# A change to a kernel

A Trainium2 kernel in raw Bass. Each change is traced through the code before it is run; then its result is given, and at the end why.

## The inputs

From the reference program:

~~~python
D_MODEL = 1024
BATCH = 1
SEQ = 256
DEPTH = 1
DEC_BATCH = 1
DEC_SEQ = 1024
PAST_LEN = 256
GRID_W = 64
EPS = 1e-6
D_FOURIER = 256
N_FOURIER_GROUPS = 4
D_FOURIER_GROUP = D_FOURIER // N_FOURIER_GROUPS
D_CONV = 256
CONV_WIDTH = 31
D_MLSTM = 512
N_HEADS_M = 4
HEAD_DIM_M = D_MLSTM // N_HEADS_M
N_DIRS = 2
CHUNK = 128
N_GATES = 2 * N_DIRS * N_HEADS_M
D_MIX = D_FOURIER + D_CONV + D_MLSTM
D_IN_PROJ = D_FOURIER + 2 * D_CONV + 4 * D_MLSTM + N_GATES
N_EXPERTS = 16
N_EXPERT_GROUPS = 4
EXPERTS_PER_GROUP = N_EXPERTS // N_EXPERT_GROUPS
TOP_K = 2
D_EXPERT = 256
N_MOD = 6
kernel_name = 'hybrid_fnet_conformer_mlstm_moe_diffusion_step'
~~~

The reference program's inputs, by name, type and shape:

~~~text
x_prompt: float32 [1, 256, 1024]
x_sample: float32 [1, 1024, 1024]
state_C: float32 [1, 1, 2, 4, 128, 128]
state_n: float32 [1, 1, 2, 4, 128]
state_m: float32 [1, 1, 2, 4]
c: float32 [1, 1024]
c_ctx: float32 [1024]
w_ada: float32 [1, 1024, 6144]
b_ada: float32 [1, 6144]
norm1_g: float32 [1, 1024]
norm2_g: float32 [1, 1024]
w_in: float32 [1, 1024, 2832]
w_fnet: float32 [1, 256, 256]
w_dw: float32 [1, 31, 256]
b_dw: float32 [1, 256]
conv_ln_g: float32 [1, 256]
conv_ln_b: float32 [1, 256]
w_pw: float32 [1, 256, 256]
b_gate: float32 [1, 16]
g_mh: float32 [1, 512]
w_out: float32 [1, 1024, 1024]
w_router: float32 [1024, 16]
b_router: float32 [16]
w_exp_gate: float32 [1, 16, 1024, 256]
w_exp_up: float32 [1, 16, 1024, 256]
w_exp_down: float32 [1, 16, 256, 1024]
final_g: float32 [1024]
~~~

## The kernel

This version passes the check below. Parts that the changes do not touch are left out, as marked.

~~~python
import numpy as np
import concourse.bass as bass
from concourse import mybir
from contextlib import ExitStack
F32 = mybir.dt.float32
F32R = mybir.dt.float32r
I32 = mybir.dt.int32
BF16 = mybir.dt.bfloat16
U32 = mybir.dt.uint32
ALU = mybir.AluOpType
ACT = mybir.ActivationFunctionType
AX = mybir.AxisListType
P = 128
D = 1024
KD = D // P
TP, TS = 256, 1024
T = TP + TS
NT = T // P
PT_TILES = TP // P
HT = T // 2
HTILES = NT // 2
GW = HT // 2
NH, HD = 4, 128
NE, NGRP, EPG = 16, 4, 4
FE = 256
# ... lines 26 to 28 left out
NCH = 23
XA, CA, GT, QQ, KK, OO = 0, 2, 4, 6, 10, 14
NSLOT = 18
NADA = 48
ADA_FIRST = 16
ROWG = 36
NBLK = 36
SK = 3
WARM = 3
HK = 4
MORE = 4
# ... lines 40 to 46 stand in the diff
NROWS1 = C_WDW + 2 * TAPS
def program(nc, a, o):
# ... lines 49 to 62 left out
    RA = sbuf("RA", [P, 8 * T])
    RS = sbuf("RS", [P, 4 * D])
    with nc.sbuf_tensor("slot_parts", [P, NSLOT * T], F32R) as slot_parts:
        aTl = slot_parts[:, 19 * D:19 * D + 2 * FE].rearrange("p (b j t) -> p b j t", b=2, j=2)
    RB = sbuf("RB", [P, NSLOT * T])
# ... lines 68 to 74 left out
    RC = sbuf("RC", [P, NT * NH * (HD + 1)])
# ... lines 76 to 78 left out
    RW = sbuf("RW", [P, 4 * D])
    RE = sbuf("RE", [P, 3 * T])
# ... lines 81 to 92 left out
    gvec = sbuf("gvec", [ROWG, 3])
# ... lines 94 to 110 left out
    def xtile(t):
        h, i = divmod(t, HTILES)
        base = (h * NSLOT + (10 if h == 0 else 0)) * HT + i * D
        return RB[:, base:base + D]
    def xntile(t):
        h, i = divmod(t, HTILES)
# ... lines 117 to 126 stand in the diff
    poscol = RB[:, posb + 512:posb + 1024]
    SPAN0 = HT - TP
    HEAD = SPAN0 - PAD
    va = HTILES * NH * (HD + 1)
    uhead = RC[:, va:va + 2 * (PAD + SPAN0)].rearrange("p (j t) -> p j t", j=2)
    ub = (NSLOT + OO) * HT
    urest = RB[:, ub:ub + 2 * (3 * PAD + HT)].rearrange("p (j t) -> p j t", j=2)
    psum = ctx.enter_context(nc.psum_tensor("psum", [P, 8, 512], F32))
# ... lines 135 to 189 left out
    def wout(k):
        reg = RS if k < 4 else RC
# ... lines 192 to 195 left out
    rb = (NSLOT + 10) * HT
    ga1 = RB[:, rb:rb + 2 * D].rearrange("p (s c) -> p s c", s=2)
    ga2 = RB[:, rb + 2 * D:rb + 4 * D].rearrange("p (s c) -> p s c", s=2)
    fg = RB[:, rb + 4 * D:rb + 5 * D]
    NX = 2
# ... lines 201 to 208 stand in the diff
    NTAB = 37 + NE + NE + P
# ... lines 210 to 217 left out
    idxS = maskb[:, 0:NBLK].bitcast(U32)
    idxsc = sbuf("idxsc", [P, 2, 1], U32)
    wslot, ofprompt = maskf[:, 0:NBLK], maskf[:, NBLK:2 * NBLK]
    idxU = maskb[:, NBLK:2 * NBLK + 1].bitcast(U32)
    idxc = sbuf("idxc", [P, 2, 1], U32)
    eidI = sbuf("eidI", [P, NBLK], I32)
    offI = sbuf("offI", [P, NBLK], I32)
    endI = sbuf("endI", [P, NE], I32)
# ... lines 226 to 232 stand in the diff
    xT = RW[:, 2 * D:4 * D].rearrange("p (b k t) -> p b k t", b=2, k=KD)
    mb = 3 * WE
    act_g = RB[:, mb:mb + 2 * FE].rearrange("p (b f) -> p b f", b=2)
    act_a = RB[:, mb + 2 * FE:mb + 4 * FE].rearrange("p (b f) -> p b f", b=2)
    assert mb + 4 * FE <= 19 * D and 19 * D + 2 * FE <= rb + 2 * D
    G_U = SK * 2 * FE
    D_U = KD * 2 * FE
    SPLIT0 = 2 * NCH + HK + NT - 1 + 2 + NT - MORE
# ... lines 241 to 264 left out
    lg_ps = sem("lg_ps")
    lpart_ps = sem("lpart_ps")
# ... lines 267 to 271 left out
    tok_ps = sem("tok_ps")
    route_ok = sem("route_ok")
    w_full = sem("w_full")
# ... lines 275 to 288 left out
    idxs_ok = sem("idxs_ok")
# ... lines 290 to 297 left out
    pos_in = sem("pos_in")
# ... lines 299 to 301 left out
    cols_ps = sem("cols_ps")
# ... lines 303 to 305 left out
    ada_used = sem("ada_used")
    pos_rows = sem("pos_rows")
    mod_ok = sem("mod_ok")
# ... lines 309 to 394 left out
        last = n == NU - 1
# ... lines 396 to 399 left out
    xs_dram = nc.dram_tensor("xs_scratch", (TS, D), F32, kind="Internal").ap()
# ... lines 401 to 403 left out
    VBANK = ((4, 5, 6, 7, 0), (4, 5, 6, 7, 2))
# ... lines 405 to 415 left out
    GBANK = (0, 1, 2, 3)
# ... lines 417 to 423 left out
    def scratch(n, r=0):
        reg = (RE, RS, RC)[r]
# ... lines 426 to 431 left out
    wsum, eidf, blk0, third = scratch(NT), scratch(NBLK), scratch(NBLK), scratch(NBLK)
    BATCH = NT - 3
# ... lines 434 to 464 left out
    def _(sp):
        for t in range(HTILES):
            src = a["x_prompt"][t * P:(t + 1) * P] if t < PT_TILES else a["x_sample"][(t - PT_TILES) * P:(t - PT_TILES + 1) * P]
            sp.dma_start(xtile(t), src).then_inc(x_in[t], 16)
# ... lines 469 to 473 left out
        for h in range(2):
            n0 = h * NCH
            def load_proj(n, r, c, free):
                sp.wait_ge(wlo_ok, free)
                src = a["w_in"][c] if isinstance(c, int) else a["w_in"][bass.ds(c, 1)].rearrange("a p k n -> (a p) k n")
                sp.dma_start(raw[:, r], src).then_inc(raw_full[r], 16)
            def load_ada(i, r, used):
                sp.wait_ge(ada_used, used)
                src = a["w_ada"][bass.ds(i, 1)].rearrange("a p k n -> (a p) k n")
# ... lines 483 to 489 stand in the diff
                load_proj(n0, n0 % 2, 0, n0 - 1)
                first = 1
# ... lines 492 to 498 stand in the diff
                        row = (t - PT_TILES) * (P // GRID_W) + g
# ... lines 500 to 531 left out
        sp.wait_ge(ada_used, NADA)
        sp.dma_start(RA[0:2, fa:fa + Q4 + 1 + P + 1], a["ctsx"]).then_inc(raw_full[1], 16)
# ... lines 534 to 541 left out
        for q in range(2):
            for n, p0 in ((ROWS64, 64), (ROWS96, 96)):
                src = a["b_ada64"] if p0 == 64 else a["b_ada96"]
                sp.dma_start(RA[p0 + q:p0 + q + 1, bada0:bada0 + n], src.rearrange("(a n) -> a n", a=1)).then_inc(pos_in, 16)
# ... lines 546 to 551 left out
        sp.dma_start(wr[:, :, :], a["w_router"]).then_inc(tab_in, 16)
# ... lines 553 to 582 left out
        def load_x(t):
            src = a["x_prompt"][t * P:(t + 1) * P] if t < PT_TILES else xs_dram[(t - PT_TILES) * P:(t - PT_TILES + 1) * P]
            sp.dma_start(xr[:, t % NX], src).then_inc(x_in[t], 16)
        def store_h2(t):
# ... lines 587 to 592 stand in the diff
            if t + NX < NT:
                sp.wait_ge(x1_ok, 2 * (t + 1))
# ... lines 595 to 618 stand in the diff
            e = sp.value_load(listI[0:1, n], min_val=0, max_val=NE - 1)
            return a["w_exp"][bass.ds(e, 1)].rearrange("a p n -> (a p) n")
        load_expert(2, listed(slice(2, 3)), 16 * WPART * 2)
        with sp.Fori(1, NE // 3) as i:
            for r in range(3):
                done = sp.value_load(endI[0:1, bass.ds(i * 3 + (r - 3), 1)], min_val=1, max_val=NBLK)
                src = listed(bass.ds(i * 3 + r, 1))
                sp.wait_ge(w_full, i * (48 * WPART) + 16 * WPART * r)
                sp.wait_ge(gu_ps, done)
                sp.wait_ge(wlo_ok, done * 3 + SPLIT0)
                load_expert(r, src, None)
        done = sp.value_load(endI[0:1, NE - 4:NE - 3], min_val=1, max_val=NBLK)
        src = listed(slice(NE - 1, NE))
        sp.wait_ge(gu_ps, done)
        sp.wait_ge(wlo_ok, done * 3 + SPLIT0)
# ... lines 634 to 640 stand in the diff
        sp.wait_ge(onehot, 4 + LATE)
        sp.wait_ge(added, pairs * 32 + 16 * (3 - LATE))
# ... lines 643 to 651 left out
    def _(gp):
        nc.gpsimd.memset(ident[:, :], 0.0).then_inc(ident_ok, 1)
        gp.wait_ge(ident_ok, 1)
        gp.affine_select(out=ident[:, :], in_=ident[:, :], compare_op=ALU.not_equal, fill=1.0, base=0,
                         pattern=[[-1, P]], channel_multiplier=1).then_inc(ident_ok, 1)
        nc.gpsimd.memset(mhalf[:, :], -0.5).then_inc(ident_ok, 1)
        nc.gpsimd.memset(ones1[:, :], 1.0).then_inc(ident_ok, 1)
        nc.gpsimd.memset(RC[:, 4 * D:5 * D], 0.0).then_inc(ident_ok, 1)
# ... lines 660 to 663 left out
        gp.wait_ge(const_ok, 3)
        gp.affine_select(out=maskf[:, :], in_=maskf[:, :], compare_op=ALU.is_ge, fill=NEG, base=0,
                         pattern=[[1, P]], channel_multiplier=-1).then_inc(const_ok, 1)
        gp.affine_select(out=maskb[:, :], in_=maskb[:, :], compare_op=ALU.is_ge, fill=NEG, base=0,
                         pattern=[[-1, P]], channel_multiplier=1).then_inc(const_ok, 1)
        gp.wait_ge(ident_ok, 4)
        for t in range(NT):
            gp.wait_ge(ss_ok, t + 1)
            nc.gpsimd.tensor_scalar(ss[:, 1, t:t + 1], ss[:, 0, t:t + 1], 1.0 / D, EPS, ALU.mult, ALU.add)\
                .then_inc(rstd_ok, 1)
            gp.wait_ge(rstd_ok, 2 * t + 1)
# ... lines 675 to 679 left out
        def head_rms(q):
            t = DONE[q][1]
            gp.wait_ge(hsq_ok, NH * (q + 1))
            nc.gpsimd.tensor_scalar(hss[:, 1, t], hss[:, 0, t], 1.0 / HD, EPS, ALU.mult, ALU.add).then_inc(hrs_ok, 1)
            gp.wait_ge(hrs_ok, 2 * q + 1)
            nc.gpsimd.tensor_tensor(hss[:, 2, t], hss[:, 1, t], mhalf[:, 0:NH], ALU.pow).then_inc(hrs_ok, 1)
        gp.wait_ge(ada_ev, KD + NADA - ADA_FIRST)
        gp.wait_ge(pos_in, 48 + 64)
        gp.wait_ge(cen_ok, 4)
        for p0, n in ((64, ROWS64), (96, ROWS96)):
            rows = RE[p0:p0 + 2, 0:n]
            nc.gpsimd.tensor_tensor(rows, rows, RA[p0:p0 + 2, bada0:bada0 + n], ALU.add).then_inc(mrow_ok, 1)
        gp.wait_ge(mrow_ok, 2)
        gp.wait_ge(zero_out, 16)
        nc.gpsimd.memset(vaug[:, :, :, HD], 1.0).then_inc(ones_ok, 1)
        gp.wait_ge(gtr_ps, 4)
        gp.wait_ge(mrow_out, 48)
        nc.gpsimd.memset(Cst[:, 0:2], 0.0).then_inc(ones_ok, 1)
        for n, (c, d, t) in enumerate(UNITS):
            gp.wait_ge(den_ok, 3 * (n + 1))
            if n == 0:
                gp.wait_ge(fn_ok, JOINED)
            nc.gpsimd.tensor_tensor(Hd[:, d, t].rearrange("p (h e) -> p h e", h=NH), numb[:, :, 0:HD],
                                    dens[:, 2, :].unsqueeze(2).broadcast_to([P, NH, HD]), ALU.mult).then_inc(h_ok, 1)
            for q in due(n, 0):
                gp.wait_ge(h_ok, n + 1)
# ... lines 706 to 708 left out
        gp.wait_ge(var_ps, 2)
        nc.gpsimd.memset(onesd[:, :], 1.0).then_inc(const_ok, 1)
        gp.wait_ge(conv, 2 * TAPS)
        nc.gpsimd.memset(upper, 1.0).then_inc(tab_ok, 1)
        gp.wait_ge(tab_ok, 1)
        gp.affine_select(out=upper, in_=upper, compare_op=ALU.is_ge, fill=0.0, base=-1,
                         pattern=[[1, P]], channel_multiplier=-1).then_inc(tab_ok, 1)
        def root(n, col):
            gp.wait_ge(ss_ok, n)
            nc.gpsimd.tensor_scalar(ss[:, 1, col:col + 1], ss[:, 0, col:col + 1], 1.0 / D, EPS, ALU.mult, ALU.add).then_inc(rstd_ok, 1)
            gp.wait_ge(rstd_ok, 2 * n - 1)
# ... lines 720 to 725 left out
        gp.wait_ge(route_ok, 2)
        for b in range(2):
            gp.wait_ge(h2_out[b], STORED)
        for r in range(2):
            nc.gpsimd.tensor_copy(idxc[:, r], idxU[:, r:r + 1]).then_inc(idx_ok, 1)
        for r in range(2):
            gp.wait_ge(idx_ok, r + 1)
            fetch(r)
        gp.wait_ge(xg_full[0], 16)
        nc.gpsimd.tensor_copy(idxc[:, 0], idxU[:, 2:3]).then_inc(idx_ok, 1)
        def add_rows(r, n, following):
            gp.wait_ge(yb_ok, n + 2)
            if not isinstance(n, int) or n > 0:
                gp.wait_ge(added, n * 16)
            gp.wait_ge(idxs_ok, n + 1)
# ... lines 741 to 749 stand in the diff
            gp.wait_ge(xg_full[1 - j], i * 16 + 16 * (j + 1))
            col = i * 2 + (3 + j)
            nc.gpsimd.tensor_copy(idxc[:, 1 - j], idxU[:, col:col + 1] if isinstance(col, int) else idxU[:, bass.ds(col, 1)])\
              .then_inc(idx_ok, 1)
# ... lines 754 to 759 stand in the diff
        with gp.Fori(0, pairs) as i:
# ... lines 761 to 763 left out
        for j in range(3 - LATE):
            add_rows(j % 2, pairs * 2 + (2 + j), bass.ds(pairs * 2 + (3 + j), 1))
        for t in range(NT):
            root(2 * NT + t + 1, t)
# ... lines 768 to 774 stand in the diff
                return
            for b in range(2):
                act.wait_ge(h2tr_ps, NT + b)
                nc.scalar.activation(cols[:, b], psum[:, 4 + b, :], ACT.Copy).then_inc(h2T_ok, 1)
        def logits_part(t):
            act.wait_ge(lpart_ps, t + 1)
            nc.scalar.activation(part[t % 2][:, :], psum[:, 6 if t < BATCH else 7, 256:256 + P], ACT.Copy).then_inc(lpart_ok, 1)
# ... lines 782 to 793 left out
        act.dma_start(rows1[:, :], a["rows1"]).then_inc(rows_in, 16)
# ... lines 795 to 801 stand in the diff
            act.dma_start(xs_dram[p0:p0 + P, :], xtile(t)).then_inc(xs_out, 16)
# ... lines 803 to 808 left out
        def first_rows(k):
            act.wait_ge(ada_used, 2 * (k + 1))
            rows = row1[:, 2 * k * P:2 * (k + 1) * P]
            nc.scalar.activation(rows, psum[:, 2 + k % 2, 0:2 * P], ACT.Copy).then_inc(ada_ev, 1)
# ... lines 813 to 818 left out
        def ada_part(j, used):
            act.wait_ge(ada_used, used)
# ... lines 821 to 824 left out
        def evac_half(h):
# ... lines 826 to 834 stand in the diff
                    act.wait_ge(hT_ok, 2 * (g - 1))
                for b, (c0, c1) in enumerate(((0, TP), (TP, HT))):
# ... lines 837 to 839 left out
        def evac_chunk(n1, bank, dst):
            act.wait_ge(cm_ps, n1)
            nc.scalar.activation(dst, psum[:, bank:bank + 2, 0:GW], ACT.Copy).then_inc(cm_ev, 1)
# ... lines 843 to 854 left out
        for h in range(2):
            n0 = h * NCH
            evac_half(h)
            if h == 0:
# ... lines 859 to 862 left out
                act.dma_start(acc_dram[T:T + P], RC[:, 4 * D:5 * D]).then_inc(zero_out, 16)
# ... lines 864 to 866 left out
            if h == 0:
                act.wait_ge(pos_in, 48)
            bank = 2 * (n0 % 2)
            cols = slice(h * HT, (h + 1) * HT)
            nc.scalar.activation(LI[:, cols].rearrange("p (g t) -> p g t", g=2), psum[0:ROWG, bank:bank + 2, 0:GW],
                                 ACT.Identity, bias=gvec[:, 0:1]).then_inc(gates_ev, 1)
            nc.scalar.activation(LF[:, cols].rearrange("p (g t) -> p g t", g=2),
                                 psum[64:64 + ROWG, bank:bank + 2, 0:GW], ACT.Copy).then_inc(cm_ev, 1)
# ... lines 875 to 900 left out
            nc.scalar.activation(PT[:, h, GT:GT + 2], PT[:, h, GT:GT + 2], ACT.Sigmoid).then_inc(gt_sig, 1)
            if h == 0:
                act.wait_ge(xs_out, 16 * (HTILES - PT_TILES))
# ... lines 904 to 921 left out
            for i in range(HTILES):
                if i < HTILES - 1:
                    act.wait_ge(vtok_ps, h * (HTILES - 1) + i + 1)
# ... lines 925 to 951 left out
        def gate_columns(q):
            act.wait_ge(gtr_ps, q + 1)
            src = psum[:, GBANK[q], 0:NT * ROWG].rearrange("p (t r) -> p t r", r=ROWG)
# ... lines 955 to 1033 left out
        def mix_high(t):
            h, cols = tile_cols(t)
            act.wait_ge(half_ps, t if t <= MORE else t + 1)
            nc.scalar.activation(mixp[:, 0], PT[:, h, 0:HK, cols], ACT.Copy).then_inc(whi_ok, 1)
        def heads_high(t):
            h, cols = tile_cols(t)
            if t == MORE:
                act.wait_ge(mod_ok, 2 * KD + 2)
# ... lines 1042 to 1045 left out
            nc.scalar.activation(headp[:, t % 2, 0], PT[:, h, QQ:QQ + 2, cols], ACT.Copy).then_inc(whi_ok, 1)
# ... lines 1047 to 1052 left out
        for t in range(NT):
# ... lines 1054 to 1057 left out
            if t == BATCH:
                act.wait_ge(lg_ps, BATCH)
                nc.scalar.activation(score[:, 0:BATCH * NE], psum[:, 6, 0:BATCH * NE], ACT.Sigmoid).then_inc(sig_ok, 1)
# ... lines 1061 to 1064 left out
            h2_transposed(t)
            logits_part(t)
# ... lines 1067 to 1073 stand in the diff
            nc.scalar.activation(xT[:, r, SK:KD].rearrange("p k t -> p (k t)"), xbanks[:, SK * P:D], ACT.Copy)
            nc.scalar.activation(xTh[:, r].rearrange("p k t -> p (k t)"), xbanks[:, 0:SK * P], ACT.Copy).then_inc(xt_ok, 1)
# ... lines 1076 to 1078 left out
        def gate_high(r, blk, read):
            need = act.value_load(eidI[0:1, blk], min_val=16 * WPART, max_val=16 * WPART * NE)
            off = act.value_load(offI[0:1, blk], min_val=0, max_val=2 * WE)
            act.wait_ge(w_full, need)
            if read is not None:
                act.wait_ge(gu_ps, read)
            nc.scalar.activation(esplit[:, r, 0, 0:G_U], wexp[:, bass.ds(off, G_U)], ACT.Copy).then_inc(whi_ok, 1)
        def down_high(r, blk, read):
            need = act.value_load(eidI[0:1, blk], min_val=16 * WPART, max_val=16 * WPART * NE)
            off = act.value_load(offI[0:1, blk], min_val=0, max_val=2 * WE)
            act.wait_ge(w_full, need)
# ... lines 1090 to 1094 left out
        def gate_silu(r, n):
            act.wait_ge(gu_ps, n)
            nc.scalar.activation(act_g[:, r], psum[:, r, 0:FE], ACT.Silu).then_inc(sg_ok, 1)
        act.wait_ge(o_ps, O_ALL)
        for b in range(2):
            act.wait_ge(h2_out[b], STORED)
# ... lines 1101 to 1108 stand in the diff
            for j in range(2):
                r = 1 - j
                a_high(j, i * 2 + (1 + j))
                x_chan(j, i * 2 + (3 + j))
# ... lines 1113 to 1127 left out
            row_high(b, n + (4 + b - LATE))
        for t in range(NT):
# ... lines 1130 to 1136 stand in the diff
        def ada(out, r):
            for k in range(KD):
                q = 32 * (k % 4)
                last = nc.tensor.matmul(out(q), silc[:, k, :], raw[:, r, k], start=(k < 4), stop=(k >= 4))
            last.then_inc(ada_used, 1)
        def positions(s0, s1):
            for s in range(s0, s1):
                nc.tensor.matmul(psum[:, 4 + s], possel[:, s, :], postab[:, :], start=True, stop=True)\
                    .then_inc(posr_ps, 1)
# ... lines 1146 to 1151 stand in the diff
                    g = 32 * (c % 4)
                    last = nc.tensor.matmul(psum[g:g + 2, 2 + k % 2, kind * P:(kind + 1) * P], silc[:, c, :], ada_raw(2 * k + kind)[:, c],
                                            start=(c < 4), stop=(c >= 4))
                last.then_inc(ada_used, 1)
                warm(filler)
        def mod_columns(k):
            pe.wait_ge(ada_ev, k + 1)
            for q in (2 * k, 2 * k + 1):
# ... lines 1160 to 1169 stand in the diff
        for h in range(2):
            n0 = h * NCH
            def input_transposes(k):
                g = h * KD + k
                if k == 0:
                    pe.wait_ge(xn_ok, HTILES * (h + 1))
                    pe.wait_ge(x_pos, 2 * (HTILES - PT_TILES)) if h == 0 else pe.wait_ge(v_ok, HTILES)
                if k == 1 and h == 1:
                    pe.wait_ge(part_ok, 14)
                    if h == 1:
                        pe.wait_ge(ada_ev, KD + 13)
                if k >= 2:
                    pe.wait_ge(f_ok, 2 * (g - 1))
                for i in range(HTILES):
                    bank, col = (4, i) if i < 2 else (5, i - 2)
                    last = nc.tensor.transpose(psum[:, 2 * (k % 2) + bank, col * P:(col + 1) * P],
                                               xntile(h * HTILES + i)[:, k * P:(k + 1) * P], ident[:, :])
                last.then_inc(tr_ps, 1)
# ... lines 1188 to 1195 left out
            def chunk(r, split, ev):
                pe.wait_ge(wlo_ok, split)
# ... lines 1198 to 1202 left out
            def first_block(k):
                pe.wait_ge(hT_ok, 2 * (KD * h + k + 1))
                last = block(n0 % 2, k)
# ... lines 1206 to 1220 stand in the diff
                pe.wait_ge(wlo_ok, n0 + 1)
                pe.wait_ge(cm_ev, evacuated(n0 - 1))
                for k in range(KD):
                    if k + 2 < KD:
                        input_transposes(k + 2)
# ... lines 1226 to 1243 left out
            def v_piece(c):
# ... lines 1245 to 1247 left out
                for i in range(HTILES):
                    bank = VBANK[h][i]
# ... lines 1250 to 1264 left out
            with pe.Fori(0, 2) as i:
                for j in range(2):
                    n = n0 + O0 + j
                    if j == 1:
                        pe.wait_ge(v_ok, HTILES * (h + 1))
                    chunk(n % 2, i * 2 + (n + 1), i * 2 + evacuated(n0 + V0 - 1 + j))
                    if h == 1:
                        if j == 0:
                            pe.wait_ge(v_ok, 2 * HTILES)
                        ada_slot(j, i * 16 + 16 * (14 + 1), i * 2 + (28 + j), i * 2 + (28 + j + KD - 1))
        pe.wait_ge(part_ok, NADA - ADA_FIRST)
        nc.tensor.matmul(psum[0:2, 7, P:2 * P], gsel, part[1][:, :], start=True, stop=True).then_inc(asum_ps, 1)
        def mm(out, lhsT, rhs, start=True, stop=True, **kw_):
            return nc.tensor.matmul(out, lhsT, rhs, start=start, stop=stop, **kw_)
        pe.wait_ge(v_ok, 2 * HTILES)
        pe.wait_ge(ada_ev, KD + NADA - ADA_FIRST)
# ... lines 1281 to 1360 left out
        pe.wait_ge(raw_full[2], 16 * ((NADA - ADA_FIRST) // 2 + 1))
# ... lines 1362 to 1368 left out
        def scores(n):
            c, d, t = UNITS[n]
            h, cols = tile_cols(t)
# ... lines 1372 to 1383 left out
        for n, (c, d, t) in enumerate(UNITS):
            h, cols = tile_cols(t)
# ... lines 1386 to 1427 left out
        def part_logits(t):
            pe.wait_ge(h2T_ok, t + 1)
            if t == BATCH:
                pe.wait_ge(mix_ok, NH * NT)
            for k in range(KD):
# ... lines 1433 to 1439 stand in the diff
            mm(psum[:, 6 if t < BATCH else 7, t * NE:(t + 1) * NE], part[t % 2][:, :], gsum4[:, :]).then_inc(lg_ps, 1)
# ... lines 1441 to 1447 left out
        for t in range(NT):
            h, cols = tile_cols(t)
            if t >= 2:
                pe.wait_ge(x1_ok, 2 * t - 3)
            for g, k in [(g, k) for g in range(2) for k in range(KD)] if t == NT - 1 else [(None, k) for k in range(KD)]:
# ... lines 1453 to 1461 left out
                if k == 2 and g == 0:
# ... lines 1463 to 1465 left out
                    positions_of(0, BATCH, psum[:, 6, 0:BATCH * NE]).then_inc(pos_ps, 1)
# ... lines 1467 to 1505 left out
        mm(psum[:, 1, 0:NE], onesd[:, :], total).then_inc(pos_ps, 1)
        def per_slot(rhs, bank, n, ready):
            pe.wait_ge(onehot, ready)
            for q in range(N2):
                last = mm(psum[:, bank, 0:n * NBLK], offhot(q), rhs[:, q], q == 0, q == N2 - 1)
            last.then_inc(tok_ps, 1)
        pe.wait_ge(x1_ok, X1_ALL)
# ... lines 1513 to 1520 stand in the diff
                pe.wait_ge(xt_ok, read)
                pe.wait_ge(xl_ok, read)
# ... lines 1523 to 1535 stand in the diff
                for xp, v in ((xTh, 0), (xTl, 0), (xTh, 1)):
                    last = mm(psum[:, r, :], xp[:, r, k], esplit[:, r, v, k * 2 * FE:(k + 1) * 2 * FE], False,
                              k == SK - 1 and v == 1)
            last.then_inc(gu_ps, 1)
            return off
# ... lines 1541 to 1545 left out
        def down(r, n, split, bank=2):
# ... lines 1547 to 1550 left out
            pe.wait_ge(wlo_ok, split)
            for g in range(2):
                for j in range(2):
                    c = G_U + j * D + g * 512
                    for ap, v in ((aTh, 0), (aTl, 0), (aTh, 1)):
                        last = mm(psum[:, bank + g, :], ap[:, r, j], esplit[:, r, v, c:c + 512], j == 0 and ap is aTh and v == 0,
# ... lines 1557 to 1565 stand in the diff
                x_trans(j, i * 16 + 32, i * 2 + (2 + j))
                gate_up(1 - j, bass.ds(i * 2 + (1 + j), 1), i * 2 + (2 + j), i * 6 + (SPLIT0 + 4 + 3 * j))
                down(j, i * 2 + (1 + j), i * 6 + (SPLIT0 + 3 + 3 * j))
        a_trans(0, pairs * 2 + 1)
        down(0, pairs * 2 + 1, pairs * 6 + (SPLIT0 + 3), 0)
# ... lines 1571 to 1581 left out
        pe.wait_ge(xt_ok, pairs * 2 + 2)
# ... lines 1583 to 1601 left out
    def _(dve):
        nc.vector.memset(psum[:, 2:4, :], 0.0).then_inc(wcol_ok, 1)
        dve.wait_ge(ident_ok, 2)
        nc.vector.tensor_reduce(gsum4[:, :], ident[:, :].rearrange("p (j q) -> p q j", j=4)[:, 0:NE, :], AX.X, ALU.add).then_inc(wcol_ok, 1)
# ... lines 1606 to 1612 stand in the diff
            dve.wait_ge(x_in[t], 32 if t == NT - 1 else 16)
            if t < HTILES:
# ... lines 1615 to 1618 left out
            else:
                dve.wait_ge(pos_rows, 16 * (NT - HTILES) * (P // GRID_W))
# ... lines 1621 to 1629 left out
        def modulation(k):
            dve.wait_ge(cols_ps, k + 2)
            kinds = slice(k, ADA_FIRST, KD)
            cols = psum[:, 2 + k % 2, 2 * P + 4 * k:2 * P + 4 * k + 4].rearrange("p (m s) -> p s m", s=2)
            nc.vector.tensor_tensor(mod[:, :, kinds], cols, bada[:, kinds].unsqueeze(1).broadcast_to([P, 2, 2]), ALU.add).then_inc(mod_ok, 1)
            dve.wait_ge(mod_ok, 2 * k + 1)
            g1 = colv[:, C_G1 + k:C_G1 + k + 1].unsqueeze(1).broadcast_to([P, 2, 1])
            nc.vector.scalar_tensor_tensor(sc1[:, :, k:k + 1], mod[:, :, KD + k:KD + k + 1], 1.0, g1, ALU.add, ALU.mult).then_inc(mod_ok, 1)
# ... lines 1638 to 1674 left out
        fw, bk = slice(0, NH), slice(32, 32 + NH)
        mprev, mlast, decs, deco = (small[:, i, :] for i in range(4))
        ch = lambda ap: ap.rearrange("p (c t) -> p c t", t=P)
        per = lambda ap, r, c0, c1: ap[r, c0 // P:c1 // P].unsqueeze(2).broadcast_to([NH, (c1 - c0) // P, P])
# ... lines 1679 to 1684 stand in the diff
            link(nc.vector.tensor_copy(rowE[fw, :], LI[fw, :]))
            link(nc.vector.tensor_scalar(rowD[fw, :], LF[fw, :], gvec[fw, 1:2], None, ALU.add))
# ... lines 1687 to 1735 left out
        def mix_tile(t):
            h, cols = tile_cols(t)
# ... lines 1738 to 1906 left out
        def mix_low(t):
            h, cols = tile_cols(t)
            dve.wait_ge(whi_ok, mix_split(t))
            nc.vector.tensor_tensor(mixp[:, 1], PT[:, h, 0:HK, cols], mixp[:, 0].bitcast(F32), ALU.subtract).then_inc(wlo_ok, 1)
        def heads_low(t):
            h, cols = tile_cols(t)
# ... lines 1913 to 1928 left out
        def then(ins):
            rsteps[0] += 1
            ins.then_inc(rstep, 1)
            dve.wait_ge(rstep, rsteps[0])
# ... lines 1933 to 1981 left out
        for q in range(2):
            nc.vector.scalar_tensor_tensor(A2[:, q], A2[:, q], 1.0, g2row, ALU.add, ALU.mult).then_inc(mod_ok, 1)
        def normed(t):
            q = 0 if t < PT_TILES else 1
            dve.wait_ge(rstd_ok, 2 * (NT + t + 1))
            if t == 0:
                dve.wait_ge(mod_ok, 2 * KD + 2)
# ... lines 1989 to 1999 left out
        for t in range(NT):
# ... lines 2001 to 2008 left out
            for i, c in enumerate(halves(t)):
# ... lines 2010 to 2015 left out
                nc.vector.tensor_tensor(x1[:, t % 2, c], x1[:, t % 2, c], xr[:, t % NX, c], ALU.add).then_inc(x1_ok, 1)
# ... lines 2017 to 2022 left out
            if t == BATCH:
                dve.wait_ge(sig_ok, 1)
                choose(0, BATCH, *pairs_a)
                nc.vector.nop().then_inc(onehot, 1)
# ... lines 2027 to 2033 left out
        both = big[:, 0:N2 * NE].rearrange("p (t j e) -> p t j e", j=2, e=NE)
# ... lines 2035 to 2054 left out
        nc.vector.tensor_tensor(blkhot[:, :, 1].rearrange("p (t j) b -> p t j b", j=2), inblk.rearrange("p (t j) b -> p t j b", j=2),
                                iota[:, 0:NT].unsqueeze(2).unsqueeze(3).broadcast_to([P, NT, 2, NBLK]), ALU.mult).then_inc(onehot, 1)
        ee = big[:, 0:NBLK * 15].rearrange("p (b e) -> p b e", e=15)
        then(nc.vector.tensor_tensor(ee, ends[:, 0:15].unsqueeze(1).broadcast_to([P, NBLK, 15]),
# ... lines 2059 to 2078 stand in the diff
        for j in range(2):
            then(nc.vector.tensor_scalar(tripm[:, j:j + 1], gsum[:, 0:1], -1.0 - j, None, ALU.add))
        nc.vector.memset(eidf[:, 0:1], 0.0).then_inc(dn_ps, 1)
        nc.vector.nop().then_inc(route_ok, 1)
# ... lines 2083 to 2096 left out
        nc.vector.nop().then_inc(route_ok, 1)
        def slot_weights():
            w20 = wtok[:, :, :].rearrange("p t j -> p (t j)")
            then(nc.vector.tensor_copy(wpart[:, 0], w20))
            then(nc.vector.tensor_tensor(wrest, w20, wpart[:, 0], ALU.subtract))
            then(nc.vector.tensor_copy(wpart[:, 1], wrest))
            then(nc.vector.tensor_tensor(wpart[:, 2], wrest, wpart[:, 1], ALU.subtract))
            for v in range(3):
                last = nc.vector.tensor_tensor(blkw[:, :, v], inblk, wpart[:, v].unsqueeze(2).broadcast_to([P, N2, NBLK]), ALU.mult)
            last.then_inc(onehot, 1)
        def slot_rows():
# ... lines 2108 to 2112 left out
            nc.vector.tensor_tensor(idxS[:, :], eidf, padrow, ALU.add).then_inc(route_ok, 1)
# ... lines 2114 to 2116 left out
        def slot_weights_in():
            dve.wait_ge(tok_ps, 2)
# ... lines 2119 to 2122 left out
        pairs = dve.value_load(tripm[0:1, 1:2], min_val=1, max_val=NBLK // 2 - 3)
        def product(r, n):
            dve.wait_ge(sg_ok, n)
            nc.vector.tensor_tensor(act_a[:, r], act_g[:, r], psum[:, r, FE:2 * FE], ALU.mult).then_inc(a_ok, 1)
# ... lines 2127 to 2130 left out
        def x_low(r, n):
            dve.wait_ge(xt_ok, n)
            nc.vector.tensor_tensor(xTl[:, r].rearrange("p k t -> p (k t)"), psum[:, 4, 0:SK * P],
                                    xTh[:, r].rearrange("p k t -> p (k t)"), ALU.subtract).then_inc(xl_ok, 1)
        def gate_low(r, blk, split):
            off = dve.value_load(offI[0:1, blk], min_val=0, max_val=2 * WE)
            dve.wait_ge(whi_ok, split)
            nc.vector.tensor_tensor(esplit[:, r, 1, 0:G_U], wexp[:, bass.ds(off, G_U)], esplit[:, r, 0, 0:G_U], ALU.subtract)\
                .then_inc(wlo_ok, 1)
        def down_low(r, blk, split):
            off = dve.value_load(offI[0:1, blk], min_val=0, max_val=2 * WE)
            for j in range(2):
                dve.wait_ge(whi_ok, split + j)
# ... lines 2144 to 2149 left out
        def scaled_rows(r, n, col, bank, gates):
# ... lines 2151 to 2154 left out
            nc.vector.scalar_tensor_tensor(yb[:, r].rearrange("p (b c) -> p b c", b=2), psum[:, bank:bank + 2, :], wslot[:, col],
                                           gates.rearrange("p (b c) -> p b c", b=2), ALU.mult, ALU.mult).then_inc(yb_ok, 1)
        def out_rows(r, n, col):
            gate_rows(n, col, gmix, n + 1)
# ... lines 2159 to 2172 stand in the diff
            a_low(j, 1 + j)
            x_low(j, 3 + j)
            down_low(1 - j, slice(1 + j, 2 + j), SPLIT0 + 5 + 3 * j)
            product(1 - j, 2 + j)
# ... lines 2177 to 2229 left out
def host_arrays(x):
# ... lines 2231 to 2239 left out
    for d in range(2):
        for kind in range(2):
            src = 2816 + d * 8 + kind * 4
# ... lines 2243 to 2325 left out
~~~

## The check

Each version is built for the chip and then run in the instruction-level simulator with its race detector on. The run must end, and the outputs must be finite and agree with the reference within bounds. A version can fail by a data race, a semaphore race, a deadlock, NaN or inf, wrong values, a read of memory that it has not written, or a refusal by the build. The simulator fills memory that was never written with NaN and refuses most reads of bytes that still belong to an earlier tile.

## Change 1, to the kernel above

~~~diff
--- before.py
+++ after.py
@@ -40,7 +40,7 @@
 LATE = 2
 HELD = (7, 9)
 LAG = 2
-FILL = (32, 36, 48, 62)
+FILL = (32, 36, 48, 52)
 NBMIN = 2 * T // P + 1
 NEG = -1.0e30
 C_CTX, C_C, C_G1, C_BDW, C_LNG, C_LNB, C_GMH, C_WDW = 0, 8, 16, 24, 26, 28, 30, 34
@@ -117,10 +117,11 @@
         base = (h * NSLOT + (0 if h == 0 else 8)) * HT + i * D
         return RB[:, base:base + D]
     rows_w = ident[:, :].bitcast(BF16)
-    ADA_HOME = [(RW, 2 * D), (RW, 3 * D)] + [(RC, i * D) for i in range(4)] + [(RB, NSLOT * HT + i * D) for i in range(ADA_FIRST - 6)]
+    ADA_HOME = ((RA, 0), (RA, 5), (RA, 1), (RA, 6), (RA, 2), (RA, 7), (RW, 2), (RW, 3),
+                (RA, 3), (RA, 8), (RC, 0), (RC, 1), (RA, 4), (RA, 9), (RC, 2), (RC, 3))
     def ada_raw(q):
-        reg, at = ADA_HOME[q]
-        return reg[:, at:at + D].rearrange("p (k n) -> p k n", k=KD)
+        reg, i = ADA_HOME[q]
+        return reg[:, i * D:(i + 1) * D].rearrange("p (k n) -> p k n", k=KD)
     possel = RB[0:16, 8 * HT:8 * HT + (HTILES - PT_TILES) * P].rearrange("r (i p) -> r i p", p=P)
     posb = (NSLOT + 16) * HT
     postab = RB[0:16, posb:posb + 512]
@@ -201,8 +202,11 @@
     xr = RB[:, 10 * HT:10 * HT + NX * D].rearrange("p (b c) -> p b c", b=NX)
     x1 = RA[:, 5 * D:7 * D].rearrange("p (b c) -> p b c", b=2)
     h2 = RE[:, 0:2 * D].rearrange("p (b c) -> p b c", b=2)
-    h2T = [RB[:, GT * HT:GT * HT + D].rearrange("p (k t) -> p k t", k=KD),
-           RB[:, (NSLOT + GT) * HT:(NSLOT + GT) * HT + D].rearrange("p (k t) -> p k t", k=KD)]
+    WE = KD * 2 * FE + 2 * D
+    FREED = HTILES
+    def h2T(t):
+        at = (NSLOT + GT) * HT if t % 2 else GT * HT if t < FREED else 10 * HT + NX * D + 8 * NE * (NT - 3)
+        return RB[:, at:at + D].rearrange("p (k t) -> p k t", k=KD)
     wr = sbuf("wr", [P, KD, 2 * NE])
     tabf = uprompt[:, :, :].rearrange("p a b -> p (a b)")
     upper = tabf[:, 0:P]
@@ -226,7 +230,6 @@
     listI = sbuf("listI", [P, NE], I32)
     trip = sbuf("trip", [P, 1], I32)
     tripm = sbuf("tripm", [P, 2], I32)
-    WE = KD * 2 * FE + 2 * D
     WPART = 3
     wexp = RB[:, 0:3 * WE]
     xg = RW[:, 0:2 * D].rearrange("p (b c) -> p b c", b=2)
@@ -483,7 +486,8 @@
                 sp.dma_start(raw[:, r], src).then_inc(raw_full[r], 16)
             if h == 0:
                 sp.dma_start(raw[:, 1], a["w_in"][1]).then_inc(raw_full[1], 16)
-                sp.wait_ge(ada_used, 2)
+                sp.wait_ge(ada_used, 8)
+                sp.dma_start(gvec[:, :], a["gvec"]).then_inc(pos_in, 16)
                 sp.dma_start(raw[:, 2], a["w_ada"][ADA_FIRST]).then_inc(raw_full[2], 16)
                 first = 2
             else:
@@ -492,7 +496,6 @@
             if h == 0:
                 sp.dma_start(raw[:, 3], a["w_ada"][ADA_FIRST + 1]).then_inc(raw_full[3], 16)
                 load_proj(2, 0, 2, 1)
-                sp.wait_ge(ada_used, ADA_FIRST)
                 for t in range(HTILES, NT):
                     sp.dma_start(xtile(t), a["x_sample"][(t - PT_TILES) * P:(t - PT_TILES + 1) * P, :]).then_inc(x_in[t], 16)
                     for g in range(P // GRID_W):
@@ -587,6 +590,14 @@
             sp.wait_ge(h2_ok, 2 * (t + 1) + (2 if t == NT - 1 else 0))
             sp.dma_start(h2_dram[t * P:(t + 1) * P], h2[:, t % 2]).then_inc(h2_out[t % 2], 16)
             sp.dma_start(acc_dram[t * P:(t + 1) * P], x1[:, t % 2]).then_inc(h2_out[t % 2], 16)
+        WP = WE // WPART
+        def load_part(r, src, q):
+            sp.dma_start(wexp[:, r * WE + q * WP:r * WE + (q + 1) * WP], src[:, q * WP:(q + 1) * WP]).then_inc(w_full, 16)
+        def load_expert(r, src, came):
+            if came is not None:
+                sp.wait_ge(w_full, came)
+            for q in range(WPART):
+                load_part(r, src, q)
         for t in range(NX):
             load_x(t)
         for t in range(NT):
@@ -595,24 +606,20 @@
                 load_x(t + NX)
             if t < NT - 1:
                 store_h2(t)
-        WP = WE // WPART
-        def load_expert(r, src, came):
-            if came is not None:
-                sp.wait_ge(w_full, came)
-            for q in range(WPART):
-                sp.dma_start(wexp[:, r * WE + q * WP:r * WE + (q + 1) * WP], src[:, q * WP:(q + 1) * WP]).then_inc(w_full, 16)
+            if FREED <= t < FREED + WPART:
+                sp.wait_ge(lpart_ps, FREED)
+                load_part(0, a["w_exp"][0], t - FREED)
         sp.wait_ge(o_ps, O_ALL)
         sp.wait_ge(x1_ok, X1_ALL)
         sp.wait_ge(wlo_ok, SPLIT0)
+        sp.wait_ge(lpart_ps, NT - 1)
         load_expert(1, a["w_exp"][1], None)
         store_h2(NT - 1)
-        sp.wait_ge(lg_ps, NT)
-        load_expert(0, a["w_exp"][0], None)
         sp.wait_ge(mix_ok, NH * NT)
         for q in range(2):
             sp.dma_start(ga2[:, q], modrow_dram[q, 3 * D:4 * D].partition_broadcast(P)).then_inc(rows_b, 16)
         sp.dma_start(fg, a["final_g"].partition_broadcast(P)).then_inc(rows_b, 16)
-        sp.wait_ge(route_ok, 4)
+        sp.wait_ge(route_ok, 5)
         sp.wait_ge(xg_full[0], 16)
         sp.wait_ge(xg_full[1], 16)
         def listed(n):
@@ -634,7 +641,7 @@
         load_expert(0, src, 16 * WPART * (NE - 1))
         pairs = sp.value_load(tripm[0:1, 0:1], min_val=1, max_val=NBLK // 2 - 2)
         sp.wait_ge(out_done, 16 * 6)
-        sp.wait_ge(route_ok, 5)
+        sp.wait_ge(route_ok, 6)
         sp.wait_ge(tok_ps, 2)
         sp.dma_start(token, a["token"].partition_broadcast(P)).then_inc(tab_in, 16)
         sp.wait_ge(w_full, 16 * WPART * NE)
@@ -741,9 +748,6 @@
             nc.gpsimd.tensor_copy(idxsc[:, 1 - r], idxS[:, following]).then_inc(idxs_ok, 1)
             nc.gpsimd.indirect_dma_start(acc_dram, bass.IndirectOffsetOnAxis(ap=idxsc[:, r], axis=0), yb[:, r], None,
                                          compute_op=ALU.add).then_inc(added, 16)
-        gp.wait_ge(route_ok, 5)
-        nc.gpsimd.tensor_copy(idxsc[:, 0], idxS[:, 0:1]).then_inc(idxs_ok, 1)
-        pairs = gp.value_load(tripm[0:1, 1:2], min_val=1, max_val=NBLK // 2 - 3)
         def refill(i, j):
             gp.wait_ge(xt_ps, i * 2 + (j + 1))
             gp.wait_ge(idx_ok, i * 2 + (3 + j))
@@ -754,6 +758,9 @@
             fetch(j)
         for j in range(2):
             refill(0, j)
+        gp.wait_ge(route_ok, 6)
+        nc.gpsimd.tensor_copy(idxsc[:, 0], idxS[:, 0:1]).then_inc(idxs_ok, 1)
+        pairs = gp.value_load(tripm[0:1, 1:2], min_val=1, max_val=NBLK // 2 - 3)
         for j in range(2):
             refill(1, j)
             add_rows(j, j, slice(j + 1, j + 2))
@@ -768,7 +775,7 @@
     @block.scalar
     def _(act):
         def h2_transposed(t):
-            cols = h2T[t % 2][:, :, :].rearrange("p (b k) t -> p b (k t)", b=2)
+            cols = h2T(t).rearrange("p (b k) t -> p b (k t)", b=2)
             act.wait_ge(h2tr_ps, t + 1)
             if t < NT - 1:
                 nc.scalar.activation(cols, psum[:, 4:6, :], ACT.Copy).then_inc(h2T_ok, 1)
@@ -795,7 +802,6 @@
         act.dma_start(rows2[:, :], a["rows2"]).then_inc(rows_in, 16)
         act.dma_start(possel[:, :, :], a["possel"]).then_inc(pos_in, 16)
         act.dma_start(postab[:, :], a["postab"]).then_inc(pos_in, 16)
-        act.dma_start(gvec[:, :], a["gvec"]).then_inc(pos_in, 16)
         act.dma_start(poscol[:, :], a["poscol"]).then_inc(x_in[NT - 1], 16)
         def store_sample(t):
             p0 = (t - PT_TILES) * P
@@ -826,9 +832,11 @@
             for k in range(KD):
                 g = h * KD + k
                 if h == 0:
-                    first_rows(k)
                     if k == 0:
+                        first_rows(0)
                         high(0, 16, None)
+                    if k + 1 < KD:
+                        first_rows(k + 1)
                     act.wait_ge(mod_ok, 2 * (k + 1))
                 act.wait_ge(tr_ps, g + 1)
                 if g >= 2:
@@ -1067,7 +1075,6 @@
         act.wait_ge(lg_ps, NT)
         nc.scalar.activation(score[:, BATCH * NE:], psum[:, 7, BATCH * NE:NTE], ACT.Sigmoid).then_inc(sig_ok, 1)
         act.wait_ge(route_ok, 3)
-        pairs = act.value_load(tripm[0:1, 0:1], min_val=1, max_val=NBLK // 2 - 2)
         xbanks = psum[:, 4:6, :].rearrange("p b c -> p (b c)")
         def x_chan(r, n):
             act.wait_ge(xt_ps, n)
@@ -1101,8 +1108,10 @@
         gate_high(0, slice(0, 1), None)
         x_chan(0, 1)
         down_high(0, slice(0, 1), None)
+        act.wait_ge(route_ok, 4)
+        pairs = act.value_load(tripm[0:1, 0:1], min_val=1, max_val=NBLK // 2 - 2)
+        x_chan(1, 2)
         gate_silu(0, 1)
-        x_chan(1, 2)
         act.wait_ge(tok_ps, 2)
         gate_high(1, slice(1, 2), None)
         with act.Fori(0, pairs) as i:
@@ -1130,7 +1139,11 @@
             final_square(t)
     @block.tensor
     def _(pe):
+        def warm(n, bank=1):
+            for _ in range(n):
+                nc.tensor.matmul(psum[:, bank, 0:2 * P], rows_w[:, 0:P], rows_w[:, :], start=True, stop=True)
         pe.wait_ge(ident_ok, 2)
+        warm(18)
         pe.wait_ge(rows_in, 32)
         nc.tensor.transpose(psum[:, 7, 0:NROWS1], rows1[:, :], ident[0:NROWS1, 0:NROWS1])
         nc.tensor.transpose(psum[:, 7, NROWS1:NROWS1 + ADA_FIRST], rows2[:, :], ident[0:ADA_FIRST, 0:ADA_FIRST]).then_inc(cols_ps, 1)
@@ -1146,6 +1159,7 @@
         def first_ada(k, filler=0):
             if k >= 2:
                 pe.wait_ge(ada_ev, k - 1)
+                pe.wait_ge(mod_ok, 2 * k - 3)
             pe.wait_ge(ada_in[k], 32)
             for kind in range(2):
                 for c in range(KD):
@@ -1160,10 +1174,8 @@
                 last = nc.tensor.matmul(psum[:, 2 + k % 2, 2 * P + 2 * q:2 * P + 2 * q + 2], row1[:, q * P:(q + 1) * P], gsel,
                                         start=True, stop=True)
             last.then_inc(cols_ps, 1)
-        def warm(n, bank=1):
-            for _ in range(n):
-                nc.tensor.matmul(psum[:, bank, 0:2 * P], rows_w[:, 0:P], rows_w[:, :], start=True, stop=True)
-        pe.wait_ge(pos_in, 48)
+        warm(4)
+        pe.wait_ge(pos_in, 32)
         positions(0, HTILES - PT_TILES)
         pe.wait_ge(silc_ok, 1)
         pe.wait_ge(wcol_ok, 2)
@@ -1206,15 +1218,19 @@
                 if k == KD - 1:
                     last.then_inc(cm_ps, 1)
             if h == 0:
+                first_ada(0, WARM)
+                first_ada(1, WARM)
+                input_transposes(0)
+                mod_columns(0)
                 for k in range(KD):
-                    first_ada(k, WARM if k < 2 else 0)
-                    input_transposes(k)
-                    mod_columns(k)
-                    if k == 1:
+                    if k + 2 < KD:
+                        first_ada(k + 2)
+                    if k + 1 < KD:
+                        input_transposes(k + 1)
+                        mod_columns(k + 1)
+                    if k == 0:
                         pe.wait_ge(wlo_ok, 1)
-                    if k >= 1:
-                        first_block(k - 1)
-                first_block(KD - 1)
+                    first_block(k)
             else:
                 input_transposes(0)
                 input_transposes(1)
@@ -1433,7 +1449,7 @@
                 if k == 4 and t == NT - 1:
                     pe.wait_ge(h2T_ok, NT + 1)
                 g = 32 * (k % 4)
-                last = mm(psum[g:g + 32, 6 if t < BATCH else 7, 256:256 + P], wr[:, k], h2T[t % 2][:, k], k < 4, k >= 4)
+                last = mm(psum[g:g + 32, 6 if t < BATCH else 7, 256:256 + P], wr[:, k], h2T(t)[:, k], k < 4, k >= 4)
             last.then_inc(lpart_ps, 1)
         def logits(t):
             pe.wait_ge(lpart_ok, t + 1)
@@ -1513,8 +1529,6 @@
         warm(FILL[2], 3)
         per_slot(blkhot, 2, 2, 3)
         warm(FILL[3], 3)
-        pe.wait_ge(route_ok, 3)
-        pairs = pe.value_load(trip[0:1, 0:1], min_val=1, max_val=NBLK // 2 - 1)
         def x_trans(r, full, read):
             pe.wait_ge(xg_full[r], full)
             if read is not None:
@@ -1523,13 +1537,15 @@
             for k in range(KD):
                 last = nc.tensor.transpose(psum[:, 4 + k // 4, (k % 4) * P:(k % 4 + 1) * P], xg[:, r, k * P:(k + 1) * P], ident[:, :])
             last.then_inc(xt_ps, 1)
-        def gate_up(r, blk, have, split):
+        def gate_up(r, blk, have, split, between=None):
             need = pe.value_load(eidI[0:1, blk], min_val=16 * WPART, max_val=16 * WPART * NE)
             off = pe.value_load(offI[0:1, blk], min_val=0, max_val=2 * WE)
             pe.wait_ge(w_full, need)
             pe.wait_ge(xt_ok, have)
             for k in range(SK, KD):
                 mm(psum[:, r, :], xT[:, r, k], wexp[:, bass.ds(off + k * 2 * FE, 2 * FE)], k == SK, False)
+            if between is not None:
+                between()
             pe.wait_ge(xl_ok, have)
             pe.wait_ge(wlo_ok, split)
             for k in range(SK):
@@ -1557,9 +1573,11 @@
                                   j == 1 and v == 1)
             last.then_inc(dn_ps, 1)
         x_trans(0, 16, None)
-        gate_up(0, slice(0, 1), 1, SPLIT0 + 1)
+        pe.wait_ge(route_ok, 3)
+        gate_up(0, slice(0, 1), 1, SPLIT0 + 1, lambda: x_trans(1, 16, 1))
+        pe.wait_ge(route_ok, 4)
+        pairs = pe.value_load(trip[0:1, 0:1], min_val=1, max_val=NBLK // 2 - 1)
         per_slot(blkw, 3, 3, 4)
-        x_trans(1, 16, 1)
         with pe.Fori(0, pairs) as i:
             for j in range(2):
                 a_trans(j, i * 2 + (1 + j))
@@ -1606,7 +1624,7 @@
         dve.wait_ge(cols_ps, 1)
         nc.vector.tensor_copy(colv[:, :], psum[:, 7, 0:NROWS1]).then_inc(cols_ok, 1)
         nc.vector.tensor_copy(bada[:, :], psum[:, 7, NROWS1:NROWS1 + ADA_FIRST]).then_inc(cols_ok, 1)
-        dve.wait_ge(pos_in, 48)
+        dve.wait_ge(pos_in, 32)
         dve.wait_ge(x_in[NT - 1], 16)
         def add_pos(t):
             s = t - PT_TILES
@@ -1679,6 +1697,7 @@
         def gate_logs():
             dve.wait_ge(cm_ev, EV + 1)
             dve.wait_ge(gates_ev, 2)
+            dve.wait_ge(pos_in, 48)
             dve.wait_ge(u_ok, 4)
             link(nc.vector.memset(rowD, 0.0))
             link(nc.vector.memset(rowE, 0.0))
@@ -2059,20 +2078,21 @@
                                      iota[:, 0:NBLK].unsqueeze(2).broadcast_to([P, NBLK, 15]), ALU.is_le))
         then(nc.vector.tensor_scalar(counts, nblk, 0.0, None, ALU.is_gt))
         then(nc.vector.memset(counts[:, 0:2], 1.0))
+        dve.wait_ge(tok_ps, 1)
+        then(nc.vector.tensor_scalar(blk0, psum[:, 2, 0:NBLK], -1.0, 0.0, ALU.add, ALU.max))
+        nc.vector.memset(idxU[:, NBLK:NBLK + 1], 0).then_inc(route_ok, 1)
+        nc.vector.scalar_tensor_tensor(idxU[:, 0:NBLK], psum[:, 2, NBLK:2 * NBLK], float(P), blk0, ALU.mult, ALU.add).then_inc(route_ok, 1)
         then(nc.vector.tensor_tensor(ee, ee, counts[:, 0:15].unsqueeze(1).broadcast_to([P, NBLK, 15]), ALU.mult))
         then(nc.vector.tensor_reduce(eidf, ee, AX.X, ALU.add))
-        then(nc.vector.tensor_scalar(third, eidf, 1.0, 1.0, ALU.max, ALU.add))
+        then(nc.vector.tensor_scalar(third, eidf, 1.0, None, ALU.add))
         then(nc.vector.tensor_scalar(eidI[:, :], third, 16.0 * WPART, None, ALU.mult))
         m5 = big[:, 0:NBLK * 5].rearrange("p (b m) -> p b m", m=5)
         then(nc.vector.tensor_tensor(m5, eidf.unsqueeze(2).broadcast_to([P, NBLK, 5]),
                                      iota[:, 3:16:3].unsqueeze(1).broadcast_to([P, NBLK, 5]), ALU.is_ge))
-        dve.wait_ge(tok_ps, 1)
-        then(nc.vector.tensor_scalar(blk0, psum[:, 2, 0:NBLK], -1.0, 0.0, ALU.add, ALU.max))
-        nc.vector.memset(idxU[:, NBLK:NBLK + 1], 0).then_inc(route_ok, 1)
-        nc.vector.scalar_tensor_tensor(idxU[:, 0:NBLK], psum[:, 2, NBLK:2 * NBLK], float(P), blk0, ALU.mult, ALU.add).then_inc(route_ok, 1)
         then(nc.vector.tensor_reduce(third, m5, AX.X, ALU.add))
         then(nc.vector.scalar_tensor_tensor(eidf, third, -3.0, eidf, ALU.mult, ALU.add))
         then(nc.vector.tensor_scalar(offI[:, :], eidf, float(WE), None, ALU.mult))
+        nc.vector.nop().then_inc(route_ok, 1)
         then(nc.vector.tensor_scalar(eidf[:, 0:17], iota[:, 1:35:2], ends[:, 15:16], None, ALU.is_lt))
         then(nc.vector.tensor_reduce(gsum[:, 0:1], eidf[:, 0:17], AX.X, ALU.add))
         then(nc.vector.tensor_copy(trip[:, :], gsum[:, 0:1]))
@@ -2159,14 +2179,14 @@
             scaled_rows(r, n, col, 2, gmix)
         for b in range(2):
             dve.wait_ge(h2_out[b], STORED)
-        slot_weights()
         gate_low(0, slice(0, 1), SPLIT0 + 1)
         x_low(0, 1)
+        slot_weights()
         slot_rows()
+        x_low(1, 2)
+        product(0, 1)
         down_low(0, slice(0, 1), SPLIT0 + 2)
-        product(0, 1)
         slot_weights_in()
-        x_low(1, 2)
         gate_low(1, slice(1, 2), SPLIT0 + 4)
         gate_difference()
         for j in range(2):
~~~

### Trace

1. Hunks in order.
- FILL[3] 62→52: `warm` count, bank 3.
- `ADA_HOME`: the 16 ada tiles move to RA 0-9, RW 2-3 and RC 0-3.
- `h2T(t)` becomes a function; even t≥5 goes to a new RB place. `WE` moves up.
- SP: `ada_used` wait 2→8; gvec load moved here from ACT; the `ada_used` 16 wait before the second-half x loads removed.
- SP: `load_part`; expert 0 loaded in three parts at t=5,6,7; expert 1 after `lpart_ps` NT-1; route_ok 4→5 and 5→6.
- GpSimd: `idxsc`/`pairs` moved after the first refills.
- ACT: `first_rows` one step ahead; `x_chan(1,2)` before `gate_silu(0,1)`; `pairs` at route_ok 4.
- PE: warm(18), warm(4); ada pipeline one step ahead; new `mod_ok` wait; `between` inside `gate_up`.
- DVE: pos_in 48→32, new 48 in `gate_logs`; route block reordered; `third` loses its `max(e,1)`; new nop on route_ok; tail reordered.

2. warm(18) reads `rows_w`, which is ident seen as BF16, after `ident_ok` 2, so both GpSimd writes are done. It writes bank 1 columns 0:256, which `first_block` later restarts. FILL only shortens a dummy loop. Closed.

3. Does any ada home get overwritten before PE reads it? RA holds 8*1280=10240 columns, ten slots of 1024; RC holds 5160, and slots 0-3 end at 4096, below the zeroed 4096:5120. RW 2 and 3 are q=6,7, k=3. `ada_used` grows by 2 per k, so 8 means `first_ada(3)` is done before `raw[:, 2]` is loaded, if raw is RW as the old wait of 2 (RW was q=0,1) indicates. The view of hT and the ada loads are in left-out lines. With hT half by half in RA, hT k=4 covers 2560:3200, slots 2 and 3 (q=4 and q=8). `input_transposes(4)` is issued after `first_ada(5)`, so both have been read. hT k=6 covers slots 3 and 4 (q=12, k=6), and transposes(6) follow `first_ada(7)`. The printed lines show no overlap; the removed 16 wait guarded RB homes that no longer exist.

4. Can the new ada order deadlock or collide in banks 2,3? `first_ada(2)` waits ada_ev 1 and mod_ok 1. `first_rows(0)` needs ada_used 2, and `modulation(0)` needs cols_ps 2, given by `mod_columns(0)`, already issued. `first_ada(k)` waits 2k-3, the first increment of modulation(k-2), the instruction that reads that bank. Middle trip k=3: `first_ada(5)` needs ada_ev 4 and mod_ok 7, from `first_rows(3)` and modulation(3). `mod_columns(3)` was issued in trip 2, and ACT reaches `first_rows(3)` in its trip 2. Last: `mod_columns(7)` needs ada_ev 8, from ACT trip 6 after ada_used 16, reached in PE trip 5. No cycle; bank 2 is never read while PE writes it.

5. gvec: possel and postab give pos_in 32. gvec is issued only after ada_used 8, and PE reaches `first_ada(3)` after its own pos_in 32 wait and after mod_ok 3, so DVE has passed its 32 too. gvec cannot fill either count. ACT waits 48 before the bias read, and `gate_logs` waits 48. Closed.

6. h2T: even t≥5 sits at 6400+2048+8*16*7=9344..10368, beyond xr (6400..8448), inside expert slot 1 (6144..12288). Expert 1 waits `lpart_ps` 9, so `part_logits(8)` has read it. Expert 0 covers 0..6144; the old even place 2560..3584 is last read by `part_logits(4)`, and lpart_ps 5 covers it. Half-0 PT reads belong to tiles 0-4, whose products precede that logit step on PE. The 896 columns skipped are some scratch in left-out lines.

7. route_ok order: idxU memset 1, idxU 2, new nop 3 (after eidI, offI), trip nop 4, list nop 5, idxS 6. Readers: GpSimd 2 for idxU; ACT and PE 3 for eidI/offI and 4 for the trip values; SP 5; GpSimd and SP 6. All agree.

8. Tail order: PE's `x_trans(1,16,1)` inside `gate_up` waits xt_ok 1 and xl_ok 1. DVE `x_low(0,1)` gives the latter after `gate_low`, fed by ACT `gate_high`. ACT `x_chan(1,2)` then gets xt_ps 2, and PE's bank 0 finishes, giving gu_ps 1 for the silu and `product(0,1)`. GpSimd `refill(0,j)` needs xt_ps 1 and 2, which come without route_ok 6. No deadlock.

9. Does `w_full` still name the expert it waits for? `eidI` is 48*(e+1): 48 for e=0, where the old `max(e,1)` gave 96 for e=0 and e=1. Expert 0's three DMAs give 16 each, 48 in all. Then SP runs `load_expert(1, a["w_exp"][1], None)`: `came` is None, so w_full is not waited for. Before it stand waits on o_ps, x1_ok, wlo_ok and lpart_ps, none of which comes from a weight DMA. Thus DMAs of both experts can be in flight on one semaphore.

10. Does the SP queue order close it? The Trainium skill's DMA page says completion is not FIFO per issuing engine, and that two DMAs in flight sharing a semaphore let the later one's increments fill the earlier one's count. So w_full can reach 48 with 32 from expert 0 and 16 from expert 1. PE's `pe.wait_ge(w_full, need)` and ACT's wait in `gate_high` for block 0 (expert 0) could then pass with a third of the slot still landing. Other loads do hold the order: expert 2 waits 96, and the Fori waits i*144+48*r before each next expert. The e=1 need of 96 is safe. Only the new 48 is not.

11. Weighing: steps 2 to 8 close on printed lines, apart from left-out views. Step 9's fault stands on every schedule as an ambiguous wait: a threshold of 48 on a counter fed by unordered DMAs. In practice the early parts probably land long before, so values would likely be right, but the ordering is absent. The forecast is a semaphore race report on `w_full`.

Verdict before the run: it fails with a semaphore race (chance of passing: 21 in 100).

### Result

The version passed the check. It also gave the right result on a Trainium2 chip.

## Why change 1 passed

A near version failed with a data race:

~~~text
PsumBankConflict: PSUM bank conflict (core 0): DVE READ(psum) and the earlier PE WRITE(psum) both use PSUM bank 2, partitions 0-31, and nothing orders them: the earlier instruction is PE instruction #87 and engine DVE is only synchronized with PE instructions through #78.
Prior Instruction I-2882 :  PE Matmult out=[dt.float32@psum_set+1152:[[4096, 2], [1, 128]]] in=[dt.float32@RA_set+7168:[[10240, 128], [1, 128]], dt.float32@silc_set:[[16, 128], [1, 2]]] start_tensor_calc=True stop_tensor_calc=False tile_size=(128, 32) tile_position=(0, 0) 
[cut]
~~~

From that version to this one:

~~~diff
--- before.py
+++ after.py
@@ -1160,4 +1160,5 @@
             if k >= 2:
                 pe.wait_ge(ada_ev, k - 1)
+                pe.wait_ge(mod_ok, 2 * k - 3)
             pe.wait_ge(ada_in[k], 32)
             for kind in range(2):
~~~

The riskiest place is the ada pipeline, now one step ahead. In the new loop `first_ada(k + 2)` is issued before `first_block(k)`. Both `first_ada(k)` and the columns read by `modulation(k - 2)` use bank `2 + k % 2`.

The near version lacked `pe.wait_ge(mod_ok, 2 * k - 3)`, and its message fits that line. The output offset 1152 is 2*512+128, which is bank 2, `kind` 1. `RA_set+7168` is slot 7, so q = 5 and k = 2. The DVE read is likely `modulation(0)`, since the message does not name its line. `ada_ev` only shows that ACT has emptied the rows, not that DVE has read the columns. `modulation(k - 2)` makes its first increment number 2(k-2)+1 = 2k-3, on the instruction that reads the bank, so the added wait orders the pair.

In the older loop, `first_block(k - 2)` stood before `first_ada(k)`. It waits on `hT_ok`. The lines that raise that count are left out, but it likely follows ACT's evacuation of the same step, which comes after `act.wait_ge(mod_ok, 2 * (k + 1))`; that would have protected the bank.

The deciding rule comes from the Trainium skill's PSUM page and the message: two engines may not touch one bank and quadrant unordered.

The trace in hindsight. Steps 10 and 11 went wrong. Step 9 holds: a need of 48 with DMAs of both experts possibly outstanding. Step 10 then treated `pe.wait_ge(w_full, need)` as the only order. ACT and DVE first run a printed loop on `h2_out[b], STORED`. PE's first read follows a fetch that GpSimd issues after the same waits. `store_h2(NT - 1)` is issued on SP after both experts.

The same DMA page says a semaphore increment lands only after every earlier write from that SDMA engine. These transfers over 128 partitions, with 128 rows outermost in DRAM too, use all 16 engines. If `STORED` counts the last tile (its value is not printed, but the fetch needs those rows), expert 0 has landed by then. That the checker accepts the 48 is shown by the run; by which rule is not shown. Step 11's "on every schedule" was unfounded.

Step 4 found the real risk and closed it correctly, yet the verdict ranked it below step 10.

To carry over. When a producer is moved a step ahead over alternating PSUM banks, check that it waits for the last reader of the bank, not only for the engine that emptied part of it. Before calling a shared DMA count ambiguous, follow the consumers' other waits on later DMAs of the same queue.
